# A change to a kernel

A Trainium2 kernel in raw Bass. Each change is traced through the code before it is run; then its result is given, and at the end why.

## The inputs

From the reference program:

~~~python
D_MODEL = 1024
BATCH = 1
SEQ = 512
DEPTH = 1
CHUNK = 64
Q_BLOCK = 128
D_CONV = D_MODEL // 2
CONV_WIDTH = 31
N_DIFF_HEADS = 4
DIFF_HEAD_DIM = 64
VALUE_HEAD_DIM = 2 * DIFF_HEAD_DIM
D_ATTN = N_DIFF_HEADS * VALUE_HEAD_DIM
D_IN = 2 * D_CONV + 3 * D_ATTN
REL_BUCKETS = 32
REL_MAX_DIST = 128
N_EXPERTS = 32
TOP_K = 4
D_FF = D_MODEL
SWIGLU_LIMIT = 7.0
SWIGLU_ALPHA = 1.702
MOE_BLOCK = 128
EPS = 1e-5
kernel_name = "hybrid_conv_diffattn_moe_block"
_drawn_inputs = setup_inputs
def setup_inputs(seed: int = 0) -> dict:
    key = jax.random.key(seed)
    ks = jax.random.split(key, 21)
    f32 = jnp.float32
    def nrm(k, shape, scale):
        return jax.random.normal(k, shape, f32) * scale
    return {
        "x": nrm(ks[0], (BATCH, SEQ, D_MODEL), 1.0),
        "norm_mix_g": 1.0 + nrm(ks[1], (DEPTH, D_MODEL), 0.02),
        "w_in": nrm(ks[2], (DEPTH, D_MODEL, D_IN), D_MODEL ** -0.5),
        "conv_w": nrm(ks[3], (DEPTH, CONV_WIDTH, D_CONV), CONV_WIDTH ** -0.5),
        "conv_b": nrm(ks[4], (DEPTH, D_CONV), 0.01),
        "conv_ln_g": 1.0 + nrm(ks[5], (DEPTH, D_CONV), 0.02),
        "conv_ln_b": nrm(ks[6], (DEPTH, D_CONV), 0.01),
        "q_norm_g": 1.0 + nrm(ks[7], (DEPTH, 2, DIFF_HEAD_DIM), 0.02),
        "k_norm_g": 1.0 + nrm(ks[8], (DEPTH, 2, DIFF_HEAD_DIM), 0.02),
        "lambda_qk": nrm(ks[9], (DEPTH, 4, DIFF_HEAD_DIM), 0.1),
        "subln_g": 1.0 + nrm(ks[10], (DEPTH, VALUE_HEAD_DIM), 0.02),
        "rel_bias": nrm(ks[11], (REL_BUCKETS, N_DIFF_HEADS), 0.5),
        "w_out": nrm(ks[12], (DEPTH, D_CONV + D_ATTN, D_MODEL), (D_CONV + D_ATTN) ** -0.5),
        "norm_ffn_g": 1.0 + nrm(ks[13], (DEPTH, D_MODEL), 0.02),
        "router_w": nrm(ks[14], (DEPTH, D_MODEL, N_EXPERTS), D_MODEL ** -0.5),
        "router_b": nrm(ks[15], (DEPTH, N_EXPERTS), 0.01),
        "w_gate_up": nrm(ks[16], (DEPTH, N_EXPERTS, D_MODEL, 2 * D_FF), D_MODEL ** -0.5),
        "b_gate_up": nrm(ks[17], (DEPTH, N_EXPERTS, 2 * D_FF), 0.01),
        "w_down": nrm(ks[18], (DEPTH, N_EXPERTS, D_FF, D_MODEL), D_FF ** -0.5),
        "b_down": nrm(ks[19], (DEPTH, N_EXPERTS, D_MODEL), 0.01),
    }
def setup_inputs(seed=0):
    import zlib
    import numpy as np
    out = dict(_drawn_inputs(seed))
    spreads = {}
    factors = {'conv_b': 3.393, 'conv_ln_b': 3.882, 'router_b': 3.047, 'b_gate_up': 8.0, 'b_down': 8.0}
    for name, (base, spread) in spreads.items():
        noise = np.random.default_rng([zlib.crc32(name.encode()), seed]).standard_normal(out[name].shape)
        drawn = base * np.exp(spread * noise) if base else spread * noise
        out[name] = __import__('jax').numpy.asarray(drawn.astype(out[name].dtype))
    for name, factor in factors.items():
        out[name] = (out[name] * factor).astype(out[name].dtype)
    return out
~~~

## The kernel

This version passes the check below. Parts that the changes do not touch are left out, as marked.

~~~python
import math
from contextlib import ExitStack
import concourse.bass as bass
from concourse import mybir
F32 = mybir.dt.float32
F32R = mybir.dt.float32r
I32 = mybir.dt.int32
U32 = mybir.dt.uint32
ALU = mybir.AluOpType
ACT = mybir.ActivationFunctionType
AX = mybir.AxisListType
P = 128
S, D = 512, 1024
T, KT = S // P, D // P
# ... lines 15 to 18 left out
E, TOPK, FF = 32, 4, 1024
# ... lines 20 to 25 left out
ITEMS = E + EXTRA
PLACES = ITEMS + 4
NOWHERE = 1 << 20
REL = S + P
CW = 2048
RING, FRONT_RING, HI = 12, 6, 3
N_FRONT = 14
PER_ITEM = 12
UP, DOWN = 8, 4
# ... lines 35 to 50 left out
def build(nc, x, norm_mix_g, w_in, conv_w, conv_b, conv_ln_g, conv_ln_b, q_norm_g, k_norm_g,
          lambda_qk, subln_g, rel_bias, w_out, norm_ffn_g, router_w, router_b,
          w_gate_up, b_gate_up, w_down, b_down, onehot, out):
    ctx = ExitStack()
    with ctx:
        base = (nc.sbuf_base + 63) // 64 * 64
        def at(name, shape, dt, offset):
            return nc.alloc_sbuf_tensor_at(name, shape, dt, offset=base + offset)
        def sem(name):
            return ctx.enter_context(nc.semaphore(name))
        ring = at("ring", [P, RING, CW], F32, 0)
        wlo = at("wlo", [P, RING, CW], F32R, 0)
        whi = at("whi", [P, HI, CW], F32R, RING * CW * 4)
        c0 = (RING + HI) * CW * 4
        ident = at("ident", [P, P], F32, c0)
        ident_r = at("ident_r", [P, P], F32R, c0 + 512)
# ... lines 67 to 75 stand in the diff
        row_e = at("row_e", [P, E], F32, c0 + 5376)
        cw_sb = at("cw_sb", [P, 4, TAPS], F32, c0 + 5504)
        vecs = at("vecs", [P, 40], F32, c0 + 6016)
        thr = vecs[:, 28:29]
# ... lines 80 to 84 left out
        stat = at("stat", [P, 48], F32, c0 + 6176)
# ... lines 86 to 88 left out
        item_e = at("item_e", [P, PLACES], F32, c0 + 6368)
        item_e_i = at("item_e_i", [1, PLACES], I32, c0 + 6592)
        item_row_i = at("item_row_i", [1, PLACES], I32, c0 + 6816)
        last_item_i = at("last_item_i", [1, 2], I32, c0 + 7040)
        slots = at("slots", [P, 5, 2], I32, c0 + 7072)
        slots_moved = at("slots_moved", [P, 4, 2], I32, c0 + 5504)
        r0 = c0 + 7168
# ... lines 96 to 110 left out
        h1 = at("h1", [P, T, D], F32, r0)
# ... lines 112 to 135 left out
        lg = at("lg", [P, T, E], F32, k0)
        onehj = at("onehj", [P, 2, TOPK, E], F32, c0 + 3072)
        prod = at("prod", [P, TOPK, E], F32, k0 + 1024)
# ... lines 139 to 141 left out
        dest = at("dest", [P, T, TOPK], I32, k0 + 3456)
        payload = at("payload", [P, T, TOPK, 2], I32, k0 + 3520)
# ... lines 144 to 146 left out
        e96 = at("e96", [96, P], F32, r0 + 28672)
        r96 = at("r96", [96, P], F32, r0 + 29184)
        xg = at("xg", [P, D], F32, r0 + 16384)
        xT_hi = at("xT_hi", [P, KT, P], F32R, r0 + 20480)
        xT_lo = at("xT_lo", [P, KT, P], F32R, r0 + 24576)
        aT_hi = at("aT_hi", [P, KT, P], F32R, r0 + 28672)
        aT_lo = at("aT_lo", [P, KT, P], F32R, r0 + 32768)
# ... lines 154 to 163 stand in the diff
        bias_rows = nc.dram_tensor("bias_rows", [H, P * REL], F32).ap()
        hn_rows = nc.dram_tensor("hn_rows", [S, D], F32).ap()
        slot_table = nc.dram_tensor("slot_table", [E * S, 2], I32).ap()
        x_loaded = [sem(f"x_loaded{t}") for t in range(T)]
        slot_loaded = [sem(f"slot_loaded{s}") for s in range(RING)]
        tab_loaded, gmix_loaded, small_loaded = sem("tab_loaded"), sem("gmix_loaded"), sem("small_loaded")
        g_ffn_loaded, braw_loaded = sem("g_ffn_loaded"), sem("braw_loaded")
        bias_stored, bias_loaded = sem("bias_stored"), sem("bias_loaded")
        table_filled, hn_stored = sem("table_filled"), sem("hn_stored")
        consts, cast_step, dve_step, act_step = sem("consts"), sem("cast_step"), sem("dve_step"), sem("act_step")
        ss1_done, xs_done, xT_done, uhi_done, u_ready = (
            sem("ss1_done"), sem("xs_done"), sem("xT_done"), sem("uhi_done"), sem("u_ready"))
        tab_ready, brow_done, brow_evac, bias_masked, bhi_done, bias_split = (
            sem("tab_ready"), sem("brow_done"), sem("brow_evac"), sem("bias_masked"), sem("bhi_done"),
            sem("bias_split"))
        lam_sum, lam_exp = sem("lam_sum"), sem("lam_exp")
        hi_ready, lo_ready, chunk_used = sem("hi_ready"), sem("lo_ready"), sem("chunk_used")
        a_evac, g_sig, conv_in, conv_dve, conv_pool = (
            sem("a_evac"), sem("g_sig"), sem("conv_in"), sem("conv_dve"), sem("conv_pool"))
        cw_turned, cw_ready, products = sem("cw_turned"), sem("cw_ready"), sem("products")
        qk_evac, v_evac, qk_std, qk_scaled = sem("qk_evac"), sem("v_evac"), sem("qk_std"), sem("qk_scaled")
        qkT_done, qT_evac, kT_evac = sem("qkT_done"), sem("qT_evac"), sem("kT_evac")
        scores_done, max_ready, exp_done, pd_ready = (
            sem("scores_done"), sem("max_ready"), sem("exp_done"), sem("pd_ready"))
        pdT_done, pdT_evac, pv_done, o_evac, o_std, o_scaled = (
            sem("pdT_done"), sem("pdT_evac"), sem("pv_done"), sem("o_evac"), sem("o_std"), sem("o_scaled"))
        oT_done, oT_hi, mix_attn, tile_done, h1_conv = (
            sem("oT_done"), sem("oT_hi"), sem("mix_attn"), sem("tile_done"), sem("h1_conv"))
        mean_done, centred, squared, var_done, std_done, normed, silu_done, conv_hi, mix_conv = (
            sem("mean_done"), sem("centred"), sem("squared"), sem("var_done"), sem("std_done"),
            sem("normed"), sem("silu_done"), sem("conv_hi"), sem("mix_conv"))
        out_done, h1_done, payload_made = sem("out_done"), sem("h1_done"), sem("payload_made")
        ss2_done, hn_ready, hnT_done, hnT_evac, logits_done = (
            sem("ss2_done"), sem("hn_ready"), sem("hnT_done"), sem("hnT_evac"), sem("logits_done"))
        top_ready, gate_exp, mask_ready, rank_done, pay_ready, rows_scattered = (
            sem("top_ready"), sem("gate_exp"), sem("mask_ready"), sem("rank_done"), sem("pay_ready"),
            sem("rows_scattered"))
        e96_ready, count_done, flag_ready, prefix_done, tables_ready, items_done, items_ready = (
            sem("e96_ready"), sem("count_done"), sem("flag_ready"), sem("prefix_done"), sem("tables_ready"),
            sem("items_done"), sem("items_ready"))
        bhl_hi, bhl_ready = sem("bhl_hi"), sem("bhl_ready")
        first_slots = [sem(f"first_slots{n}") for n in range(4)]
        xg_cleared, next_slots, xg_loaded, move_step, gates_ready, y_scattered, y_free = (
# ... lines 207 to 217 stand in the diff
        SPLIT_TAP = 25
        POOL_TAPS = [(3, w) for w in range(1, TAPS)] + [(2, w) for w in range(SPLIT_TAP, TAPS)]
        dve_taps = [(c, w) for w in range(SPLIT_TAP) for c in (2, 0)]
        rest = [(0, w) for w in range(SPLIT_TAP, TAPS)]
# ... lines 222 to 234 left out
        def chunk(body, number):
            return body * PER_ITEM + number + N_FRONT
# ... lines 237 to 242 left out
        def _(sp):
            for t in range(T):
                sp.dma_start(h1[:, t, :], x[t * P:(t + 1) * P, :]).then_inc(x_loaded[t], 16)
            for c in range(N_FRONT):
# ... lines 247 to 252 left out
                if c >= FRONT_RING:
                    sp.wait_ge(chunk_used, c - FRONT_RING + 1)
# ... lines 255 to 270 left out
            for m in range(2 * UP + DOWN):
                if m == PER_ITEM - 3:
                    sp.wait_ge(hn_stored, 16 * T)
                if m == PER_ITEM - 1:
                    sp.wait_ge(xg_loaded, 16)
                if m >= PER_ITEM:
                    sp.wait_ge(chunk_used, chunk(0, m) - PER_ITEM + 1)
                elif m >= FRONT_RING:
                    last = max(c for c in range(N_FRONT) if c % FRONT_RING == slot(m))
                    sp.wait_ge(chunk_used, last + 1)
# ... lines 281 to 285 left out
            last = sp.value_load(last_item_i[0:1, 0:1], min_val=E - 1, max_val=ITEMS - 1)
            with sp.Fori(1, last) as b:
                e_next = sp.value_load(item_e_i[0:1, bass.ds(b + 1, 1)], min_val=0, max_val=E - 1)
                e_this = sp.value_load(item_e_i[0:1, bass.ds(b, 1)], min_val=0, max_val=E - 1)
                for k in range(UP):
                    sp.wait_ge(chunk_used, chunk(b, UP + k) - PER_ITEM + 1)
# ... lines 292 to 294 left out
                for j in range(DOWN):
                    n = 2 * UP + j
                    sp.wait_ge(chunk_used, chunk(b, n) - PER_ITEM + 1)
# ... lines 298 to 301 left out
            for j in range(DOWN):
                sp.wait_ge(chunk_used, chunk(last, UP + j) - PER_ITEM + 1)
# ... lines 304 to 307 left out
        def _(pool):
            n = 0
            def const(ins):
                nonlocal n
                n += 1
                ins.then_inc(consts, 1)
                pool.wait_ge(consts, n)
            const(nc.gpsimd.memset(ident[:, :], 0.0))
            const(nc.gpsimd.memset(tri[:, :], 1.0))
            const(nc.gpsimd.affine_select(out=ident[:, :], in_=ident[:, :], compare_op=ALU.not_equal,
                                          fill=1.0, base=0, pattern=[[-1, P]], channel_multiplier=1))
            const(nc.gpsimd.affine_select(out=tri[:, :], in_=tri[:, :], compare_op=ALU.is_gt,
                                          fill=0.0, base=0, pattern=[[1, P]], channel_multiplier=-1))
            const(nc.gpsimd.memset(eps, EPS))
            const(nc.gpsimd.memset(u_pad[:, :, 0:PAD], 0.0))
            const(nc.gpsimd.memset(inv_dc[:, :], 1.0 / DC))
            const(nc.gpsimd.memset(ones[:, :], 1.0))
            const(nc.gpsimd.memset(no_token[:, :, 0:1], NOWHERE))
            const(nc.gpsimd.memset(no_token[:, :, 1:2], 0))
            for b in range(3):
                const(nc.gpsimd.memset(thr[b * E:(b + 1) * E], float(P * (b + 1))))
            const(nc.gpsimd.iota(iota_e[:, :], pattern=[[1, E]], base=0, channel_multiplier=0,
                                 allow_small_or_imprecise_dtypes=True))
            const(nc.gpsimd.iota(row_e[:, :], pattern=[[S, E]], base=0, channel_multiplier=0,
                                 allow_small_or_imprecise_dtypes=True))
# ... lines 333 to 338 stand in the diff
            smalls = 0
            def small(dst, src):
                nonlocal smalls
# ... lines 342 to 358 left out
            nc.gpsimd.tensor_scalar(acc[:, 3, :], u_pad[:, 3, 0:S], cw_sb[:, 3, 0:1], cb[:, 3:4], ALU.mult,
                                    ALU.add).then_inc(conv_pool, 1)
            for n, (c, w) in enumerate(POOL_TAPS, 1):
# ... lines 362 to 365 left out
                nc.gpsimd.tensor_tensor(acc[:, c, :], acc[:, c, :], conv_tmp[:, n % 4, :],
                                        ALU.add).then_inc(conv_pool, 1)
# ... lines 368 to 370 left out
            pool.wait_ge(chunk_used, N_FRONT)
# ... lines 372 to 378 left out
            for t in range(T):
                pool.wait_ge(pay_ready, t + 1)
# ... lines 381 to 387 left out
            pool.wait_ge(rows_scattered, 16 * T * TOPK)
            last_token = pool.to_reg(S - 1)
            def gather(n, place):
                if isinstance(n, int) and n == 0:
                    pool.wait_ge(hn_stored, 16 * T)
# ... lines 393 to 400 left out
            def scatter(n, place):
                pool.wait_ge(y_ready, n + 1)
                pool.sem_inc(pool_passed, 1)
                pool.indirect_dma_start(
                    out=out, out_offset=bass.IndirectOffsetOnAxis(ap=slots[:, place, 0:1], axis=0),
                    in_=y_sb[:, :], in_offset=None, bounds_check=last_token,
                    oob_is_err=False, compute_op=ALU.add).then_inc(y_scattered, 16)
# ... lines 408 to 425 left out
            load_first_slots(0)
            pool.wait_ge(first_slots[0], 16)
            pool.sem_inc(gates_ready, 1)
# ... lines 429 to 434 stand in the diff
            pool.wait_ge(first_slots[3], 16)
            pool.wait_ge(out_stored, 16 * T)
            pool.wait_ge(items_ready, 1)
            last = pool.value_load(last_item_i[0:1, 0:1], min_val=E - 1, max_val=ITEMS - 1)
            with pool.Fori(1, last) as b:
                row_after = pool.value_load(item_row_i[0:1, bass.ds(b + 4, 1)], min_val=0, max_val=E * S - P)
# ... lines 441 to 446 left out
                pool.dma_start(slots[:, 4, :], slot_table[bass.ds(row_after, P), :]).then_inc(next_slots, 16)
            before_last = pool.value_load(last_item_i[0:1, 1:2], min_val=E - 2, max_val=ITEMS - 2)
            scatter(before_last, 0)
            scatter(last, 1)
            pool.wait_ge(next_slots, last * 16)
            pool.sem_inc(pool_passed, 1)
        @block.scalar
        def _(act):
# ... lines 455 to 459 left out
            for t in range(T):
                act.wait_ge(x_loaded[t], 16)
                nc.scalar.activation(xs[:, t, :], h1[:, t, :], ACT.Square, accum_out=ss1[:, t:t + 1]).then_inc(act_step, 1)
            act.wait_ge(act_step, T)
            nc.scalar.activation(rstd1[:, :], ss1[:, :], ACT.Sqrt, bias=eps, scale=1.0 / D).then_inc(ss1_done, 1)
            for h in range(H):
                act.wait_ge(brow_done, h + 1)
                nc.scalar.activation(rows_st[:, h, 0:512], bank(h), ACT.Copy).then_inc(brow_evac, 1)
                nc.scalar.activation(rows_st[:, h, 512:REL], bank(4 + h)[:, 0:REL - 512], ACT.Copy).then_inc(brow_evac, 1)
            def hi_front(c):
                act.wait_ge(slot_loaded[c % FRONT_RING], 16 * (c // FRONT_RING + 1))
                if c >= HI:
                    act.wait_ge(chunk_used, c - HI + 1)
                nc.scalar.activation(whi[:, c % HI, :], ring[:, c % FRONT_RING, :], ACT.Copy).then_inc(hi_ready, 1)
            hi_front(0)
            act.wait_ge(gmix_loaded, 16)
            for k in range(KT):
                act.wait_ge(xT_done, k + 1)
                nc.scalar.activation(uT_hi[:, k, :], bank(k), ACT.Copy, scale=gmix[:, k:k + 1]).then_inc(uhi_done, 1)
            hi_front(1)
            hi_front(2)
            nc.scalar.activation(ident_r[:, :], ident[:, :], ACT.Copy).then_inc(cast_step, 1)
            act.wait_ge(bias_masked, 1)
            nc.scalar.activation(bias_hi[:, :, :], bias_raw[:, :, :], ACT.Copy).then_inc(bhi_done, 1)
            hi_front(3)
            act.wait_ge(chunk_used, 2)
            for c in range(4):
                nc.scalar.activation(u_pad[:, c, PAD:PAD + S], bank(c), ACT.Copy).then_inc(a_evac, 1)
            hi_front(4)
            hi_front(5)
            act.wait_ge(chunk_used, 4)
# ... lines 491 to 511 left out
            def qk_out(which, tok, first_bank, used):
                act.wait_ge(chunk_used, used)
                for t in range(T):
# ... lines 515 to 518 left out
                    nc.scalar.activation(tok[:, t, :], bank(first_bank + t), ACT.Copy).then_inc(qk_evac, 1)
# ... lines 520 to 535 left out
            for h in range(H):
                act.wait_ge(qkT_done, h + 1)
                nc.scalar.activation(qT[:, h, :], bank(4 + h), ACT.Copy, scale=qg).then_inc(qT_evac, 1)
            act.wait_ge(chunk_used, 10)
            for t in range(T):
                nc.scalar.activation(v_tok[:, t, :], bank(t), ACT.Copy).then_inc(v_evac, 1)
# ... lines 542 to 553 left out
            def o_out(qb):
                act.wait_ge(pv_done, H * (qb + 1))
                nc.scalar.activation(o_tok[:, qb, :], bank(6), ACT.Copy).then_inc(o_evac, 1)
# ... lines 557 to 566 left out
            def silu():
# ... lines 568 to 572 left out
                nc.scalar.activation(uT_hi[:, 0:4, :], ln_tmp[:, :, :], ACT.Copy).then_inc(conv_hi, 1)
            beside = {SQUARE: square_centred, DEVIATION: deviation, SILU: silu, HI13: lambda: hi_front(13)}
            exps(0)
            for i in range(len(units)):
# ... lines 577 to 586 left out
                nc.scalar.activation(pdT[:, i % 2, 0:(qb + 1) * P], bank(4 + i % 2)[:, 0:(qb + 1) * P],
                                     ACT.Copy).then_inc(pdT_evac, 1)
# ... lines 589 to 600 left out
            for t in range(T):
                act.wait_ge(oT_done, t + 1)
                nc.scalar.activation(uT_hi[:, 4:8, t * P:(t + 1) * P], bank(t).rearrange("p (h c) -> p h c", h=H),
                                     ACT.Copy, scale=sg).then_inc(oT_hi, 1)
            def root(t):
                act.wait_ge(h1_done, t + 1)
                nc.scalar.activation(hn[:, t, :], h1[:, t, :], ACT.Square, accum_out=ss2[:, t:t + 1]).then_inc(act_step, 1)
                act.wait_ge(act_step, T + t + 1)
                nc.scalar.activation(rstd2[:, t:t + 1], ss2[:, t:t + 1], ACT.Sqrt, bias=eps, scale=1.0 / D).then_inc(ss2_done, 1)
            def turned(t):
                act.wait_ge(hnT_done, t + 1)
                if t >= 2:
# ... lines 613 to 619 stand in the diff
                act.wait_ge(top_ready, t + 1)
                nc.scalar.activation(gates[:, t, 0:4], top8[:, t, 0:4], ACT.Exp, bias=gates[:, t, 4:5],
                                     accum_out=gates[:, t, 5:6]).then_inc(gate_exp, 1)
            root(0)
# ... lines 624 to 633 left out
            turned(3)
            store(2)
            store(3)
            act.wait_ge(chunk_used, N_FRONT)
# ... lines 638 to 645 stand in the diff
                act.wait_ge(chunk_used, chunk(body, number) - HI + 1)
                nc.scalar.activation(whi[:, hi_of(number), :], ring[:, slot(number), :], ACT.Copy).then_inc(hi_ready, 1)
            def xgT_out(n):
                for half in range(2):
                    act.wait_ge(xgT_done, 2 * n + half + 1)
                    nc.scalar.activation(xT_hi[:, half * 4:half * 4 + 4, :], bank(6 + half), ACT.Copy).then_inc(xgT_hi, 1)
            def sigmoid(n):
                act.wait_ge(gate_ready, n + 1)
                if not (isinstance(n, int) and n == 0):
                    act.wait_ge(act_ready, n)
                nc.scalar.activation(sig[:, :], gate[:, :], ACT.Sigmoid, scale=ALPHA).then_inc(sig_ready, 1)
            def aT_out(n):
# ... lines 658 to 665 stand in the diff
                                     scale=slots[:, place, 1:2].bitcast(F32)).then_inc(y_ready, 1)
            def body(b, first=False):
# ... lines 668 to 674 stand in the diff
                for j in range(3):
                    hi_item(b, 2 * UP + j)
                xgT_out(b + 2)
                sigmoid(b + 1)
# ... lines 679 to 693 stand in the diff
            with act.Fori(1, last) as b:
                body(b)
            before_last = act.value_load(last_item_i[0:1, 1:2], min_val=E - 2, max_val=ITEMS - 2)
# ... lines 697 to 706 stand in the diff
            def link(ins):
                nonlocal steps
                steps += 1
                ins.then_inc(dve_step, 1)
                dve.wait_ge(dve_step, steps)
            TT = nc.vector.tensor_tensor
# ... lines 713 to 716 left out
            for h in range(H):
                TS(tab_b[:, h, :], tab[:, h:h + 1].to_broadcast([BUCKETS, P]), 1.0 / SCALE, None, ALU.mult).then_inc(tab_ready, 1)
            dve.wait_ge(ss1_done, 1)
            link(nc.vector.reciprocal(rstd1[:, :], rstd1[:, :]))
            for t in range(T):
                TS(xs[:, t, :], h1[:, t, :], rstd1[:, t:t + 1], None, ALU.mult).then_inc(xs_done, 1)
# ... lines 723 to 727 left out
            for k in range(KT):
                dve.wait_ge(uhi_done, k + 1)
                STT(out=uT_lo[:, k, :], in0=bank(k), scalar=gmix[:, k:k + 1], in1=uT_hi[:, k, :].bitcast(F32),
                    op0=ALU.mult, op1=ALU.subtract).then_inc(u_ready, 1)
# ... lines 732 to 735 left out
            nc.vector.tensor_reduce(out=lam2[:, :], in_=lprod[:, :, :], axis=AX.X, op=ALU.add).then_inc(lam_sum, 1)
# ... lines 737 to 742 left out
            TT(bias_lo[:, :, :], bias_raw[:, :, :], bias_hi[:, :, :].bitcast(F32), ALU.subtract).then_inc(bias_split, 1)
# ... lines 744 to 748 left out
            TT(u_pad[:, :, PAD:], u_pad[:, :, PAD:], sig_g[:, :, :], ALU.mult).then_inc(conv_in, 1)
            tap = 0
            def conv(count):
                nonlocal tap
                for c, w in dve_taps[tap:tap + count]:
# ... lines 754 to 757 left out
                    if w == 0:
                        TS(acc[:, c, :], u_pad[:, c, 0:S], cw_sb[:, c, 0:1], cb[:, c:c + 1], ALU.mult,
                           ALU.add).then_inc(conv_dve, 1)
                    else:
                        dve.wait_ge(conv_dve, dve_taps.index((c, w - 1)) + 1)
                        STT(out=acc[:, c, :], in0=u_pad[:, c, w:w + S], scalar=cw_sb[:, c, w:w + 1],
                            in1=acc[:, c, :], op0=ALU.mult, op1=ALU.add).then_inc(conv_dve, 1)
                    tap += 1
            def qk_scale(which, tok):
# ... lines 767 to 769 left out
                TT(v, v, qk_rstd[:, which, :].unsqueeze(2).to_broadcast([P, T * 2 * H, DH]),
                   ALU.mult).then_inc(qk_scaled, 1)
# ... lines 772 to 784 left out
            for h in range(H):
                dve.wait_ge(qkT_done, H + h + 1)
                TS(kT[:, h, :], bank(4 + h), kg, None, ALU.mult).then_inc(kT_evac, 1)
# ... lines 788 to 791 left out
            def row_max(i):
# ... lines 793 to 795 left out
                link(nc.vector.tensor_reduce(
                    out=att[:, i % 2, 0:2],
                    in_=bank(2 * (i % 2), 2).rearrange("p (m k) -> p m k", m=2)[:, :, 0:nk],
                    axis=AX.X, op=ALU.max))
                TS(att[:, i % 2, 2:4], att[:, i % 2, 0:2], -SCALE, None, ALU.mult).then_inc(max_ready, 1)
            def difference(i):
# ... lines 802 to 811 left out
                STT(out=pd[:, i % 2, 0:nk], in0=prob[:, i % 2, 0, 0:nk], scalar=att[:, i % 2, 6:7],
                    in1=pd[:, i % 2, 0:nk], op0=ALU.mult, op1=ALU.add).then_inc(pd_ready, 1)
            def centre():
                dve.wait_ge(mean_done, 1)
                TT(acc[:, :, :], acc[:, :, :], bank(7).unsqueeze(1).to_broadcast([P, 4, S]), ALU.subtract).then_inc(centred, 1)
            def norm():
# ... lines 818 to 820 left out
                TT(acc[:, :, :], acc[:, :, :], std[:, :].unsqueeze(1).to_broadcast([P, 4, S]), ALU.mult).then_inc(normed, 1)
            def conv_lo():
                dve.wait_ge(conv_hi, 1)
                TT(uT_lo[:, 0:4, :], ln_tmp[:, :, :], uT_hi[:, 0:4, :].bitcast(F32), ALU.subtract).then_inc(mix_conv, 1)
            def add_tile(j):
# ... lines 826 to 828 left out
                else:
                    dve.wait_ge(chunk_used, 10 + n + 1)
                cols = slice(n * 512, (n + 1) * 512)
                TT(h1[:, t, cols], bank(7), h1[:, t, cols], ALU.add).then_inc(h1_conv, 1)
# ... lines 833 to 848 left out
            for t in range(T):
                v = o_tok[:, t, :].rearrange("p (h d) -> p h d", d=DV)
                TT(v, v, rstdo[:, t * H:(t + 1) * H].unsqueeze(2).to_broadcast([P, H, DV]), ALU.mult).then_inc(o_scaled, 1)
            add_tile(2 * T - 2)
            for t in range(T):
                cols = slice(t * P, (t + 1) * P)
                dve.wait_ge(oT_hi, t + 1)
                STT(out=uT_lo[:, 4:8, cols], in0=bank(t).rearrange("p (h c) -> p h c", h=H), scalar=sg,
                    in1=uT_hi[:, 4:8, cols].bitcast(F32), op0=ALU.mult, op1=ALU.subtract).then_inc(mix_attn, 1)
            lo_front(13)
            add_tile(2 * T - 1)
            def add_rest(t):
                if t < T - 1:
                    dve.wait_ge(out_done, t + 1)
                else:
                    dve.wait_ge(chunk_used, N_FRONT)
                if t == 0:
                    dve.wait_ge(h1_conv, 2 * T)
                TT(h1[:, t, :], bank(4 + 2 * (t % 2), 2), h1[:, t, :], ALU.add).then_inc(h1_done, 1)
            def normalise(t):
# ... lines 869 to 872 left out
                STT(out=hn[:, t, :], in0=h1[:, t, :], scalar=rstd2[:, t:t + 1], in1=g_ffn[:, :],
                    op0=ALU.mult, op1=ALU.mult).then_inc(hn_ready, 1)
            def choose(t):
# ... lines 876 to 879 left out
                TS(gates[:, t, 4:5], top8[:, t, 0:1], -1.0, None, ALU.mult).then_inc(top_ready, 1)
                link(nc.vector.max_index(out=idx8[:, :], in_max=top8[:, t, :], in_values=lg[:, t, :]))
                link(COPY(gates[:, t, 8:12], idx8[:, 0:4]))
                link(TT(ones_of, iota_e[:, :].unsqueeze(1).to_broadcast([P, TOPK, E]),
                        gates[:, t, 8:12].unsqueeze(2).to_broadcast([P, TOPK, E]), ALU.is_equal))
                link(nc.vector.tensor_reduce(out=mask[:, t, 0, :], in_=ones_of.rearrange("p j e -> p e j"),
                                             axis=AX.X, op=ALU.add))
                COPY(mask[:, t, 1:3, :], mask[:, t, 0:1, :].to_broadcast([P, 2, E])).then_inc(mask_ready, 1)
            def place(t):
                dve.wait_ge(rank_done, t + 1)
                link(TT(pos[:, :], bank(RANKS[t])[:, 0:E], row_e[:, :], ALU.add))
                link(TT(prod[:, :, :], onehj[:, t % 2], pos[:, :].unsqueeze(1).to_broadcast([P, TOPK, E]), ALU.mult))
                link(nc.vector.tensor_reduce(out=gates[:, t, 12:16], in_=prod[:, :, :], axis=AX.X, op=ALU.add))
                link(COPY(dest[:, t, :], gates[:, t, 12:16]))
                dve.wait_ge(gate_exp, t + 1)
                link(nc.vector.reciprocal(gates[:, t, 6:7], gates[:, t, 5:6]))
# ... lines 896 to 901 stand in the diff
            normalise(1)
            add_rest(2)
            normalise(2)
            choose(0)
# ... lines 906 to 913 stand in the diff
            place(3)
            dve.wait_ge(count_done, 1)
            link(TT(f96[0:96, 20:21], bank(5)[0:96, 128:129], thr[0:96], ALU.is_gt))
            link(TS(f96[0:96, 0:1], f96[0:96, 20:21], 1.0, None, ALU.mult))
            nc.vector.memset(item_e[:, ITEMS:PLACES], 0.0).then_inc(flag_ready, 1)
            dve.wait_ge(prefix_done, 1)
            link(COPY(f96[0:96, 1:2], bank(6)[0:96, 128:129]))
            TS(f96[0:96, 4:20], iota_e[0:96, 0:16], f96[0:96, 1:2], f96[0:96, 0:1], ALU.is_equal,
               ALU.mult).then_inc(tables_ready, 1)
            COPY(item_e[:, 0:E], iota_e[:, :]).then_inc(tables_ready, 1)
            dve.wait_ge(items_done, 1)
            COPY(item_e[:, E:ITEMS], bank(0)[:, 128:144]).then_inc(tables_ready, 1)
            COPY(item_row_i[0:1, 0:E], row_e[0:1, :]).then_inc(tables_ready, 1)
            COPY(item_row_i[0:1, E:ITEMS], bank(0)[0:1, 160:176]).then_inc(tables_ready, 1)
            nc.vector.memset(item_row_i[0:1, ITEMS:PLACES], 0).then_inc(tables_ready, 1)
            for i in range(2):
                TS(last_item_i[0:1, i:i + 1], bank(0)[0:1, 208:209], float(E - 1 - i), None, ALU.add).then_inc(tables_ready, 1)
# ... lines 931 to 936 stand in the diff
                   ALU.subtract).then_inc(lo_ready, 1)
            def split_xgT(n):
                for half in range(2):
                    dve.wait_ge(xgT_hi, 2 * n + half + 1)
                    TT(xT_lo[:, half * 4:half * 4 + 4, :], bank(6 + half).rearrange("p (k c) -> p k c", k=4),
                       xT_hi[:, half * 4:half * 4 + 4, :].bitcast(F32), ALU.subtract).then_inc(xgT_ready, 1)
            def split_aT(n):
                for half in range(2):
                    dve.wait_ge(aT_hi_done, 2 * n + half + 1)
                    TT(aT_lo[:, half * 4:half * 4 + 4, :], bank(6 + half).rearrange("p (k c) -> p k c", k=4),
                       aT_hi[:, half * 4:half * 4 + 4, :].bitcast(F32), ALU.subtract).then_inc(aT_ready, 1)
# ... lines 948 to 954 stand in the diff
                if not (isinstance(n, int) and n == 0):
                    dve.wait_ge(act_ready, n)
                    dve.wait_ge(sig_ready, n)
# ... lines 958 to 960 left out
            def lin_gate(n):
                dve.wait_ge(gate_ready, n + 1)
                dve.wait_ge(lin_ready, n + 1)
                STT(out=lin[:, :], in0=lin[:, :], scalar=1.0, in1=gate[:, :], op0=ALU.add,
                    op1=ALU.mult).then_inc(prod_ready, 1)
            def act_out(n):
                dve.wait_ge(prod_ready, n + 1)
                dve.wait_ge(sig_ready, n + 1)
                if not (isinstance(n, int) and n == 0):
                    dve.wait_ge(aT_done, 2 * n)
                TT(act_sb[:, :], lin[:, :], sig[:, :], ALU.mult).then_inc(act_ready, 1)
            def body(b, first=False):
                if not first:
                    lo_item(b, UP + 0)
                lin_gate(b)
                if not first:
                    lo_item(b, UP + 1)
                act_out(b)
# ... lines 979 to 985 stand in the diff
                lo_item(b, 2 * UP + 0)
                lo_item(b, 2 * UP + 1)
                clip(b + 1)
# ... lines 989 to 992 left out
            pick(0, sel_up, sel_up_ready, None)
            for k in range(UP):
                lo_item(0, k)
                if k == 1:
                    dve.wait_ge(bhl_hi, 1)
                    TT(b_hl[E:2 * E, :], b_raw[E:2 * E, :], b_hl[E:2 * E, :].bitcast(F32),
                       ALU.subtract).then_inc(bhl_ready, 1)
                if k == FIRST_HI - 1:
                    split_xgT(0)
# ... lines 1002 to 1007 stand in the diff
            last = dve.value_load(last_item_i[0:1, 0:1], min_val=E - 1, max_val=ITEMS - 1)
            with dve.Fori(1, last) as b:
                body(b)
            lin_gate(last)
            act_out(last)
# ... lines 1013 to 1019 stand in the diff
        def _(pe):
            MM = nc.tensor.matmul
            def split_mm(o, s_hi, s_lo, m_hi, m_lo, first, last):
                MM(o, s_hi, m_hi, start=first, stop=False)
                MM(o, s_lo, m_hi, start=False, stop=False)
                return MM(o, s_hi, m_lo, start=False, stop=last)
            pe.wait_ge(consts, consts_total[0])
            pe.wait_ge(tab_ready, H)
            for h in range(H):
                MM(bank(h), tab_b[:, h, :], oneh[:, 0:512], start=True, stop=True)
                MM(bank(4 + h)[:, 0:REL - 512], tab_b[:, h, :], oneh[:, 512:REL], start=True, stop=True).then_inc(brow_done, 1)
            for k in range(KT):
# ... lines 1032 to 1047 left out
            for c in range(10):
# ... lines 1049 to 1073 left out
                ins.then_inc(chunk_used, 1)
                if c == 0:
                    pe.wait_ge(u_ready, KT)
# ... lines 1077 to 1111 left out
            def half_rows(o, c, t, done):
                n, kh = W_OUT[c - 10]
                W_hi, W_lo = whi[:, c % HI, :], wlo[:, c % FRONT_RING, :]
                for kk in range(4):
                    k, cols, wk = 4 * kh + kk, slice(t * P, (t + 1) * P), slice(kk * 512, (kk + 1) * 512)
                    ins = split_mm(o, uT_hi[:, k, cols], uT_lo[:, k, cols], W_hi[:, wk], W_lo[:, wk],
                                   first=(kk == 0), last=(kk == 3))
# ... lines 1119 to 1192 left out
            def ranks(t):
# ... lines 1194 to 1199 left out
                MM(bank(RANKS[t])[:, 0:E], tri[:, :], mask[:, t, 0, :], start=(t == 0), stop=True).then_inc(rank_done, 1)
# ... lines 1201 to 1216 left out
            for t in range(T):
                ins = MM(bank(5)[0:96, 128:129], mask[:, t, :, :].rearrange("p r e -> p (r e)"), ones[:, 0:1],
                         start=(t == 0), stop=(t == T - 1))
            ins.then_inc(count_done, 1)
            pe.wait_ge(flag_ready, 1)
            MM(bank(6)[0:96, 128:129], tri[0:96, 0:96], f96[0:96, 0:1], start=True, stop=True).then_inc(prefix_done, 1)
            pe.wait_ge(tables_ready, 2)
            pe.wait_ge(e96_ready, 6)
# ... lines 1225 to 1230 stand in the diff
                    if n == 1:
                        pe.wait_ge(xgT_ready, 2)
                else:
                    pe.wait_ge(aT_ready, 2 * (n - 1))
                for half in range(2):
                    for k in range(4):
                        ins = nc.tensor.transpose(bank(6 + half)[:, k * P:(k + 1) * P],
                                                  xg[:, (half * 4 + k) * P:(half * 4 + k + 1) * P], ident[:, :])
                    ins.then_inc(xgT_done, 1)
            def transpose_act(n):
                pe.wait_ge(act_ready, n + 1)
                pe.wait_ge(xgT_ready, 2 * (n + 2))
                for half in range(2):
                    for k in range(4):
                        ins = nc.tensor.transpose(bank(6 + half)[:, k * P:(k + 1) * P],
                                                  act_sb[:, (half * 4 + k) * P:(half * 4 + k + 1) * P], ident[:, :])
                    ins.then_inc(aT_done, 1)
            def use_up(body, number, k):
                pe.wait_ge(lo_ready, chunk(body, number) + 1)
                W_hi, W_lo = whi[:, hi_of(number), :], wlo[:, slot(number), :]
                for o in range(4):
                    cols = slice(o * 512, (o + 1) * 512)
                    ins = split_mm(bank(o), xT_hi[:, k, :], xT_lo[:, k, :], W_hi[:, cols], W_lo[:, cols],
                                   first=(k == 0), last=False)
                ins.then_inc(chunk_used, 1)
            def bias_up(n):
                pe.wait_ge(sel_up_ready, n + 1)
# ... lines 1258 to 1263 stand in the diff
                for kk in range(2):
                    k = 2 * j + kk
# ... lines 1266 to 1279 stand in the diff
                        pe.wait_ge(lin_ready, b + 1)
                    if k == 6:
                        transpose_act(b)
                    use_up(b, UP + k, k)
                bias_up(b + 1)
                transpose_xg(b + 2)
                pe.wait_ge(aT_ready, 2 * (b + 1))
                if not first:
# ... lines 1288 to 1301 stand in the diff
            last = pe.value_load(last_item_i[0:1, 0:1], min_val=E - 1, max_val=ITEMS - 1)
            with pe.Fori(1, last) as b:
                body(b)
            transpose_act(last)
            pe.wait_ge(aT_ready, 2 * (last + 1))
# ... lines 1307 to 1313 stand in the diff
def kernel(**inputs):
    import numpy as np
    import concourse.bacc as bacc
    from concourse.bass_utils import run_bass_kernel_spmd
# ... lines 1318 to 1327 left out
    args.append(nc.dram_tensor("out", (S, D), F32, kind="ExternalOutput").ap())
# ... lines 1329 to 1331 left out
~~~

## The check

Each version is built for the chip and then run in the instruction-level simulator with its race detector on. The run must end, and the outputs must be finite and agree with the reference within bounds. A version can fail by a data race, a semaphore race, a deadlock, NaN or inf, wrong values, a read of memory that it has not written, or a refusal by the build. The simulator fills memory that was never written with NaN and refuses most reads of bytes that still belong to an earlier tile.

## Change 1, to the kernel above

~~~diff
--- before.py
+++ after.py
@@ -67,9 +67,8 @@
         tri = at("tri", [P, P], F32, c0 + 1024)
         inv_dc = at("inv_dc", [P, P], F32, c0 + 1536)
         ones = at("ones", [P, P], F32, c0 + 2048)
-        expert_of = at("expert_of", [2 * E, P], F32, c0 + 2560)
-        sel_up = at("sel_up", [2 * E, P], F32R, c0 + 3072)
-        sel_dn = at("sel_dn", [2 * E, P], F32R, c0 + 3584)
+        expert_of = at("expert_of", [P, P], F32, c0 + 2560)
+        sel_up = at("sel_up", [P, P], F32R, c0 + 3072)
         rw = at("rw", [P, KT, E], F32, c0 + 4096)
         rb = at("rb", [P, E], F32, c0 + 5120)
         iota_e = at("iota_e", [P, E], F32, c0 + 5248)
@@ -154,10 +153,12 @@
         gate = at("gate", [P, FF], F32, r0 + 36864)
         lin = at("lin", [P, FF], F32, r0 + 40960)
         sig = at("sig", [P, FF], F32, r0 + 45056)
-        b_raw = at("b_raw", [2 * E, 3 * D], F32, r0 + 36864)
+        b_raw = at("b_raw", [2 * E, 2 * FF], F32, r0 + 36864)
+        b_dn = at("b_dn", [E, D], F32, r0 + 32768)
         act_sb = at("act_sb", [P, FF], F32, r0 + 49152)
         y_sb = at("y_sb", [P, D], F32, r0 + 53248)
-        b_hl = at("b_hl", [2 * E, 3 * D], F32R, r0 + 57856)
+        b_hl = at("b_hl", [P, 2 * FF], F32R, r0 + 57856)
+        gateT = at("gateT", [E, T, P], F32, r0 + 66048)
         psum = ctx.enter_context(nc.psum_tensor("psum", [P, 8 * 512], F32))
         def bank(i, n=1):
             return psum[:, i * 512:(i + n) * 512]
@@ -207,11 +208,14 @@
             sem("xg_cleared"), sem("next_slots"), sem("xg_loaded"), sem("move_step"), sem("gates_ready"),
             sem("y_scattered"), sem("y_free"))
         xgT_done, xgT_hi, xgT_ready = sem("xgT_done"), sem("xgT_hi"), sem("xgT_ready")
-        sel_up_ready, sel_dn_ready, up_done = sem("sel_up_ready"), sem("sel_dn_ready"), sem("up_done")
+        sel_up_ready, up_done = sem("sel_up_ready"), sem("up_done")
         gate_ready, lin_ready, sig_ready, prod_ready, act_ready = (
             sem("gate_ready"), sem("lin_ready"), sem("sig_ready"), sem("prod_ready"), sem("act_ready"))
-        aT_done, aT_hi_done, aT_ready, down_done, y_ready = (
-            sem("aT_done"), sem("aT_hi_done"), sem("aT_ready"), sem("down_done"), sem("y_ready"))
+        aT_done, aT_hi_done, aT_ready, y_ready = (
+            sem("aT_done"), sem("aT_hi_done"), sem("aT_ready"), sem("y_ready"))
+        gd_ready, gdT_done, gdT_evac, bias_dn_done, bias_dn_added, bhl_pad = (
+            sem("gd_ready"), sem("gdT_done"), sem("gdT_evac"), sem("bias_dn_done"), sem("bias_dn_added"),
+            sem("bhl_pad"))
         pool_passed = sem("pool_passed")
         out_stored = sem("out_stored")
         W_OUT = [(0, 0), (1, 0), (0, 1), (1, 1)]
@@ -333,6 +337,7 @@
             for b in range(2):
                 const(nc.gpsimd.iota(expert_of[b * E:(b + 1) * E, :], pattern=[[0, P]], base=0,
                                      channel_multiplier=1, allow_small_or_imprecise_dtypes=True))
+            const(nc.gpsimd.memset(expert_of[2 * E:P, :], -1.0))
             consts_total[0] = n
             pool.dma_start(slot_table.rearrange("(p r) c -> p (r c)", p=P),
                            no_token[:, :, :].rearrange("p r c -> p (r c)")).then_inc(table_filled, 16)
@@ -429,6 +434,7 @@
             gather(0, 0)
             for n in range(1, 5):
                 load_first_slots(n)
+            nc.gpsimd.memset(b_hl[2 * E:P, :].bitcast(F32), 0.0).then_inc(bhl_pad, 1)
             for n in range(1, 3):
                 pool.wait_ge(first_slots[n], 16)
                 gather(n, n)
@@ -613,7 +619,6 @@
                     act.wait_ge(logits_done, t - 1)
                 nc.scalar.activation(hnT[:, t % 2, :], bank(0, 2), ACT.Copy).then_inc(hnT_evac, 1)
             def store(t):
-                act.dma_start(out[t * P:(t + 1) * P, :], h1[:, t, :]).then_inc(out_stored, 16)
                 act.wait_ge(hn_ready, t + 1)
                 act.dma_start(hn_rows[t * P:(t + 1) * P, :], hn[:, t, :]).then_inc(hn_stored, 16)
             def gates_exp(t):
@@ -638,8 +643,8 @@
             gates_exp(1)
             gates_exp(2)
             for part in range(2):
-                act.dma_start(b_raw[part * E:(part + 1) * E, 0:2 * FF], b_gate_up).then_inc(braw_loaded, 16)
-                act.dma_start(b_raw[part * E:(part + 1) * E, 2 * FF:3 * FF], b_down).then_inc(braw_loaded, 16)
+                act.dma_start(b_raw[part * E:(part + 1) * E, :], b_gate_up).then_inc(braw_loaded, 16)
+            act.dma_start(b_dn[:, :], b_down).then_inc(braw_loaded, 16)
             gates_exp(3)
             def hi_item(body, number):
                 act.wait_ge(slot_loaded[slot(number)], loads(body, number))
@@ -658,8 +663,8 @@
                 for half in range(2):
                     act.wait_ge(aT_done, 2 * n + half + 1)
                     nc.scalar.activation(aT_hi[:, half * 4:half * 4 + 4, :], bank(6 + half), ACT.Copy).then_inc(aT_hi_done, 1)
-            def y_out(n, place=0):
-                act.wait_ge(down_done, n + 1)
+            def y_out(n, used, place=0):
+                act.wait_ge(chunk_used, used)
                 act.wait_ge(gates_ready, n + 1 - place)
                 act.wait_ge(y_free, n + 1)
                 nc.scalar.activation(y_sb[:, :], bank(4, 2), ACT.Copy,
@@ -668,7 +673,7 @@
                 for k in range(2 if first else 0, 3):
                     hi_item(b, UP + k)
                 if not first:
-                    y_out(b - 1)
+                    y_out(b - 1, chunk(b - 1, 2 * UP + DOWN))
                 for k in range(3, UP):
                     hi_item(b, UP + k)
                 aT_out(b)
@@ -679,15 +684,23 @@
                 hi_item(b, 2 * UP + 3)
             for k in range(UP):
                 hi_item(0, k)
+                if k == 0:
+                    act.wait_ge(gdT_done, 1)
+                    nc.scalar.activation(gateT[:, :, :], bank(7)[0:E, :].rearrange("p (t c) -> p t c", t=T),
+                                         ACT.Copy).then_inc(gdT_evac, 1)
                 if k == 1:
-                    act.wait_ge(braw_loaded, 64)
-                    nc.scalar.activation(b_hl[:, :], b_raw[:, :], ACT.Copy).then_inc(bhl_hi, 1)
+                    act.wait_ge(braw_loaded, 48)
+                    act.wait_ge(hn_stored, 16 * T)
+                    nc.scalar.activation(b_hl[0:2 * E, :], b_raw[:, :], ACT.Copy).then_inc(bhl_hi, 1)
                 if k == FIRST_HI - 1:
                     xgT_out(0)
             hi_item(0, UP + 0)
             hi_item(0, UP + 1)
+            sigmoid(0)
+            for t in range(T):
+                act.wait_ge(bias_dn_added, t + 1)
+                act.dma_start(out[t * P:(t + 1) * P, :], h1[:, t, :]).then_inc(out_stored, 16)
             xgT_out(1)
-            sigmoid(0)
             body(0, first=True)
             act.wait_ge(items_ready, 1)
             last = act.value_load(last_item_i[0:1, 0:1], min_val=E - 1, max_val=ITEMS - 1)
@@ -697,10 +710,10 @@
             for j in range(2):
                 hi_item(last, UP + j)
             aT_out(last)
-            y_out(before_last)
+            y_out(before_last, chunk(before_last, 2 * UP + DOWN))
             hi_item(last, UP + 2)
             hi_item(last, UP + 3)
-            y_out(last, 1)
+            y_out(last, chunk(last, UP + DOWN), 1)
         @block.vector
         def _(dve):
             steps = 0
@@ -896,6 +909,13 @@
                 if t == 0:
                     dve.wait_ge(payload_made, 1)
                 TS(payload[:, t, :, 1].bitcast(F32), gates[:, t, 0:4], gates[:, t, 6:7], None, ALU.mult).then_inc(pay_ready, 1)
+            def dense_gates(t):
+                dve.wait_ge(pay_ready, t + 1)
+                link(TT(prod[:, :, :], onehj[:, t % 2],
+                        payload[:, t, :, 1].bitcast(F32).unsqueeze(2).to_broadcast([P, TOPK, E]), ALU.mult))
+                nc.vector.tensor_reduce(out=lg[:, t, :], in_=prod[:, :, :].rearrange("p j e -> p e j"),
+                                        axis=AX.X, op=ALU.add).then_inc(gd_ready, 1)
+                dve.wait_ge(gd_ready, t + 1)
             add_rest(0)
             normalise(0)
             add_rest(1)
@@ -906,8 +926,10 @@
             add_rest(3)
             place(0)
             normalise(3)
+            dense_gates(0)
             choose(1)
             place(1)
+            dense_gates(1)
             choose(2)
             place(2)
             choose(3)
@@ -931,6 +953,8 @@
             dve.wait_ge(flag_ready, 1)
             dve.wait_ge(tables_ready, 8)
             COPY(item_e_i[0:1, :], item_e[0:1, :]).then_inc(items_ready, 1)
+            dense_gates(2)
+            dense_gates(3)
             def lo_item(body, number):
                 dve.wait_ge(hi_ready, chunk(body, number) + 1)
                 TT(wlo[:, slot(number), :], ring[:, slot(number), :], whi[:, hi_of(number), :].bitcast(F32),
@@ -948,7 +972,7 @@
             def pick(n, dst, ready, used):
                 if not (isinstance(n, int) and n == 0):
                     dve.wait_ge(used, n)
-                col = item_e[0:2 * E, n:n + 1] if isinstance(n, int) else item_e[0:2 * E, bass.ds(n, 1)]
+                col = item_e[:, n:n + 1] if isinstance(n, int) else item_e[:, bass.ds(n, 1)]
                 TS(dst[:, :], expert_of[:, :], col, None, ALU.is_equal).then_inc(ready, 1)
             def clip(n):
                 dve.wait_ge(up_done, n + 1)
@@ -979,7 +1003,6 @@
                 lo_item(b, UP + 2)
                 lo_item(b, UP + 3)
                 pick(b + 1, sel_up, sel_up_ready, up_done)
-                pick(b, sel_dn, sel_dn_ready, down_done)
                 for k in range(4, UP):
                     lo_item(b, UP + k)
                 split_aT(b)
@@ -1002,6 +1025,9 @@
             dve.wait_ge(bhl_ready, 1)
             lo_item(0, UP + 0)
             clip(0)
+            for t in range(T):
+                dve.wait_ge(bias_dn_done, t + 1)
+                TT(h1[:, t, :], bank(4 + 2 * (t % 2), 2), h1[:, t, :], ALU.add).then_inc(bias_dn_added, 1)
             split_xgT(1)
             lo_item(0, UP + 1)
             body(0, first=True)
@@ -1013,7 +1039,6 @@
             lo_item(last, UP + 0)
             split_aT(last)
             lo_item(last, UP + 1)
-            pick(last, sel_dn, sel_dn_ready, down_done)
             lo_item(last, UP + 2)
             lo_item(last, UP + 3)
         @block.tensor
@@ -1225,6 +1250,10 @@
             MM(bank(0)[:, 128:145], e96[:, :], f96[0:96, 4:21], start=True, stop=True)
             MM(bank(0)[:, 160:177], r96[:, :], f96[0:96, 4:21], start=True, stop=True)
             MM(bank(0)[:, 192:209], ones[0:96, :], f96[0:96, 4:21], start=True, stop=True).then_inc(items_done, 1)
+            pe.wait_ge(gd_ready, T)
+            for t in range(T):
+                ins = nc.tensor.transpose(bank(7)[0:E, t * P:(t + 1) * P], lg[:, t, :], ident[:, :])
+            ins.then_inc(gdT_done, 1)
             def transpose_xg(n):
                 pe.wait_ge(xg_loaded, (n + 1) * 16)
                 if isinstance(n, int) and n < 2:
@@ -1258,6 +1287,13 @@
                 for o in range(4):
                     ins = MM(bank(o), sel_up[:, :], b_hl[:, o * 512:(o + 1) * 512], start=False, stop=True)
                 ins.then_inc(up_done, 1)
+            def bias_down(t):
+                o = 4 + 2 * (t % 2)
+                if t >= 2:
+                    pe.wait_ge(bias_dn_added, t - 1)
+                for n in range(2):
+                    ins = MM(bank(o + n), gateT[:, t, :], b_dn[:, n * 512:(n + 1) * 512], start=True, stop=True)
+                ins.then_inc(bias_dn_done, 1)
             def use_down(body, number, j):
                 pe.wait_ge(lo_ready, chunk(body, number) + 1)
                 W_hi, W_lo = whi[:, hi_of(number), :], wlo[:, slot(number), :]
@@ -1266,14 +1302,8 @@
                     for o in range(2):
                         cols = slice(kk * D + o * 512, kk * D + (o + 1) * 512)
                         ins = split_mm(bank(4 + o), aT_hi[:, k, :], aT_lo[:, k, :], W_hi[:, cols], W_lo[:, cols],
-                                       first=(k == 0), last=False)
+                                       first=(k == 0), last=(k == KT - 1))
                 ins.then_inc(chunk_used, 1)
-            def bias_down(n):
-                pe.wait_ge(sel_dn_ready, n + 1)
-                for o in range(2):
-                    ins = MM(bank(4 + o), sel_dn[:, :], b_hl[:, 2 * FF + o * 512:2 * FF + (o + 1) * 512],
-                             start=False, stop=True)
-                ins.then_inc(down_done, 1)
             def body(b, first=False):
                 for k in range(UP):
                     if k == 0:
@@ -1288,14 +1318,18 @@
                     pe.wait_ge(y_ready, b)
                 for j in range(DOWN):
                     use_down(b, 2 * UP + j, j)
-                bias_down(b)
             pe.wait_ge(items_ready, 1)
+            pe.wait_ge(gdT_evac, 1)
             transpose_xg(0)
             pe.wait_ge(xgT_ready, 2)
             for k in range(UP):
                 use_up(0, k, k)
             pe.wait_ge(bhl_ready, 1)
+            pe.wait_ge(bhl_pad, 1)
             bias_up(0)
+            for t in range(T):
+                bias_down(t)
+            pe.wait_ge(bias_dn_added, T)
             transpose_xg(1)
             pe.wait_ge(xgT_ready, 4)
             body(0, first=True)
@@ -1307,7 +1341,6 @@
             pe.wait_ge(y_ready, last)
             for j in range(DOWN):
                 use_down(last, UP + j, j)
-            bias_down(last)
 _INS = ["x", "norm_mix_g", "w_in", "conv_w", "conv_b", "conv_ln_g", "conv_ln_b", "q_norm_g", "k_norm_g",
         "lambda_qk", "subln_g", "rel_bias", "w_out", "norm_ffn_g", "router_w", "router_b",
         "w_gate_up", "b_gate_up", "w_down", "b_down"]
~~~

### Trace

1. The hunks, in order.
- Tensors: `expert_of` and `sel_up` grow to 128 partitions; `sel_dn` goes.
- `b_raw` shrinks to 2*FF; new `b_dn` at r0+32768; `b_hl` becomes [P, 2*FF]; new `gateT` at r0+66048.
- Semaphores: `sel_dn_ready` and `down_done` go; six new ones come.
- Pool: memset of `expert_of[64:128]` to -1; memset of `b_hl[64:128]` to 0 with `bhl_pad`.
- ACT: `store` loses the `out` DMA; bias loads total three; `y_out` waits on `chunk_used`; `gateT` evacuation; `sigmoid(0)` moved; `out` stores after `bias_dn_added`.
- DVE: `dense_gates`, a `pick` over all partitions, the `h1` adds, no `sel_dn` picks.
- PE: transposes of `lg` into bank 7, `bias_down(t)` on banks 4 to 7, `last=(k == KT - 1)`, new waits.

2. Bytes from r0. `b_raw` is 36864..45056 (gate, lin). `b_dn` is 32768..36864, exactly `aT_lo`, partitions 0..31. `b_hl` is 57856..66048, `gateT` 66048..68096. The old `b_hl` ended at 70144, so the area shrinks.

3. Does `gateT` hit something live? The old `b_hl` write covered these bytes on partitions 0..63 after `hi_item(0, 1)`. The new write waits `gdT_done`, which follows all four `gd_ready`, so routing work is finished. No printed tensor is live there.

4. `b_dn` lifetime. Its DMA is issued after ACT's `chunk_used >= N_FRONT`, beside the old `b_raw` load. What occupied r0+32768 before is in lines left out. Later, `aT_lo` is written by `split_aT(0)`, behind `aT_done`, which PE raises after `pe.wait_ge(bias_dn_added, T)`. All `b_dn` reads precede that. Its load: `braw_loaded` reaches 2*16+16=48, ACT waits 48, then `bhl_hi`, DVE `bhl_ready`, and PE waits `bhl_ready` before `bias_down`. Ordered.

5. Does the Pool memset of `b_hl[64:128]` race on newly touched partitions? Before it, Pool passed `rows_scattered` (all `pay_ready`) and `hn_stored` in `gather(0, 0)`. So `hn`, its gain and the logits inputs are finished. Routing tables under k0 could still be live. The passing code writes `b_hl` on partitions 0..63 from ACT with nothing ordering it behind the count matmuls that read `mask`, so a column overlap with that block would already race there; the exact k0 line is left out. PE waits `bhl_pad` before `bias_up(0)`. The memset writes an F32 view, legal for Pool in SBUF; its zeros are exact. Whether a builder objects to zeros written through an F32 view of an F32R tensor, the Trainium skill does not say.

6. `pick` on 128 rows. Rows 64..127 of `expert_of` are -1 from a const, counted in `consts_total`. `item_e` is written on all partitions: iota, `bank(0)[:, 128:144]` from a 128-column stationary, and memset. Items are at least 0, so rows 64..127 of `sel_up` are 0, times 0 in `b_hl`. No NaN.

7. `onehj` (c0+3072..4096) aliases `sel_up`. The slot is t%2. `dense_gates(0)` precedes `choose(1)` and `choose(2)`; `dense_gates(1)` precedes `choose(2)` and `choose(3)`; tiles 2 and 3 keep slots 0 and 1 until after `items_ready`. `pick(0)` follows `dve.wait_ge(gd_ready, 4)`. Alive each time.

8. Inside `dense_gates`: it waits `pay_ready` t+1, the multiply is linked, the reduction writes `lg[:, t, :]`, and DVE waits `gd_ready`. `choose(t)` has finished with `lg[t]` by then, and the next write of `prod` is behind that wait. Scatters only read `payload`. The value is gate times one-hot summed over four choices, hence the dense gate.

9. PE transposes. `gd_ready >= 4` needs DVE past `items_done`, and PE raised `items_done` just before: no cycle. Four [128,32] transposes fill bank 7, partitions 0..31, columns t*128. Is bank 7 still being read? `h1` adds and rank reads on DVE all precede `gd_ready` 4. ACT reads it after `gdT_done`; PE waits `gdT_evac` before `transpose_xg(0)` reuses banks 6 and 7.

10. ACT progress at that point. `hi_item(0, 0)` needs `chunk_used` 14-3+1=12, met by the front. Then the `gdT_done` wait; DVE's dense work precedes its first `lo_item(0, 0)`. The later `hn_stored >= 64` wait concerns stores already issued. No loop of waits.

11. `bias_down`. t=0 uses banks 4,5; t=1 banks 6,7, whose xg(0) readers finished at `xgT_ready` 2. t=2 waits `bias_dn_added` 1, t=3 waits 2, then PE waits 4 before `transpose_xg(1)`. K=32 operands both start at partition 0, N=512, one bank each, `start=True`. DVE adds with one PSUM input.

12. Order across engines: PE `bias_up(0)`, DVE `clip(0)`, the four adds; ACT does `hi_item(0, 8)` (20) and `hi_item(0, 9)` (21), both under 22, then `sigmoid(0)`, then the stores as adds land, then `xgT_out(1)`. DVE reaches `split_xgT(1)` after its adds. PE's transpose of xg(1) waits for adds only. `out_stored` reaches 64 and Pool waits for it before scattering. Does anything earlier need the scatters? Gathers 1 and 2 come before that wait. Progress holds.

13. `clip(0)` overwrites `b_raw` bytes: ACT's read is closed by `bhl_hi`, DVE's own by `dve.wait_ge(bhl_ready, 1)`. `sigmoid(0)` writes 45056 onward, outside `b_raw`.

14. `y_out` counts. chunk(b, n)=12b+n+14. After the front and eight up chunks: 22; body(0) adds 8+4, giving 34 = chunk(0, 20). A middle body b=5: 22+72=94 = 60+20+14. Last: 22+12*last+4 = chunk(last, 12). For `before_last`: 12*(last-1)+34 = 22+12*last, the count before the tail. All agree. PE still waits `y_ready` before rewriting banks 4,5.

15. Values: the bias leaves the scaled output and is added as gate times `b_down` for all tokens, in fp32, before the stores. The split down product now closes with `stop` at k=7. The sum is the same.

16. Weighing: no definite fault is met. The riskiest new access is the Pool memset of `b_hl[64:128]`, closed toward PE by `pe.wait_ge(bhl_pad, 1)`; its F32 view and the placements in omitted lines leave some doubt. The forecast is a pass.

Verdict before the run: it passes the check (chance of passing: 80 in 100).

### Result

The version passed the check. It also gave the right result on a Trainium2 chip.

## Why change 1 passed

A near version read memory that it had not written, or went out of bounds:

~~~text
RuntimeError: Attempt to read data for sbuf tensor b_dn_131 (id: 88) accessed memory that's potentially conflicting with
  - sig_129 (line 58, 
~~~

From that version to this one:

~~~diff
--- before.py
+++ after.py
@@ -155,5 +155,5 @@
         sig = at("sig", [P, FF], F32, r0 + 45056)
         b_raw = at("b_raw", [2 * E, 2 * FF], F32, r0 + 36864)
-        b_dn = at("b_dn", [E, D], F32, r0 + 36864 + 8192)
+        b_dn = at("b_dn", [E, D], F32, r0 + 32768)
         act_sb = at("act_sb", [P, FF], F32, r0 + 49152)
         y_sb = at("y_sb", [P, D], F32, r0 + 53248)
~~~

The placement of `b_dn` could most easily have broken the kernel. At `r0 + 32768` its 4096 bytes are those of `aT_lo`. Their next printed writer is `split_aT(0)`. It waits for `aT_hi_done`, which needs `aT_done` from `transpose_act(0)`. PE issues that in `body(0, first=True)`, after `pe.wait_ge(bias_dn_added, T)`. Each DVE add behind that count waits for `bias_dn_done`, so every read of `b_dn` has ended.

The near version differs only in `r0 + 36864 + 8192`, which is 45056, the start of `sig`. There `sigmoid(0)` writes the bytes after `gate_ready`. DVE raises that in `clip(0)`, before the four adds, and nothing makes the sigmoid wait for `bias_dn_done`. While `bias_down` still has tiles to read, `sig` can own the bytes. The message names both tensors: a read of `b_dn` met memory that conflicts with `sig`. Which of the tiles was being read is not printed.

The deciding rule comes from the code and the message: unless one instruction reads the buffer and writes the later owner in place, as the `TT` from `ring` to `wlo` does, a buffer may share bytes with a later owner only if that owner's writes to them are ordered after the buffer's earlier reads of them, and the buffer writes them again before any later read. A chip run of the near version was not run; its missing order would remain there.

The trace in hindsight. The forecast was right. Step 4 decided it: it puts `b_dn` over `aT_lo` and orders `split_aT(0)` behind `bias_dn_added`. Step 12 is false in "PE's transpose of xg(1) waits for adds only": `transpose_xg(1)` also waits for `xg_loaded` at 32 and `xgT_ready` at 2; both can be met, so progress still holds. Steps 4 and 5 left the earlier tenants of the area to left-out lines, and step 5 leaned partly on the passing code. Step 16 ranked the `b_hl` memset above the `b_dn` placement, where the near version broke. The pass settles that the build accepts the zeros through an F32 view, and that the simulator found no conflict with hidden tenants.

To carry over. When a change places a new operand over a scratch buffer, find the first later write under each name sharing its bytes and check that a wait orders it after the operand's last read. Here `aT_lo` had such a wait and `sig` had none.
